# A change to a kernel

A Trainium2 kernel in raw Bass. Each change is traced through the code before it is run; then its result is given, and at the end why.

## The inputs

From the reference program:

~~~python
D_MODEL = 1024
BATCH = 1
SEQ = 512
DEPTH = 1
DEC_BATCH = 1
DEC_SEQ = 64
PAST_LEN = 512
CHUNK = 64
MIX_WIDTH = D_MODEL
R_WIDTH = MIX_WIDTH // 2
R_HEAD = 64
R_HEADS = R_WIDTH // R_HEAD
DECAY_LORA = 64
AAA_LORA = 64
GATE_LORA = 128
R_PROJ = 3 * R_WIDTH + DECAY_LORA + AAA_LORA + GATE_LORA
R_GN_EPS = R_HEAD * 1e-5
M_WIDTH = MIX_WIDTH - R_WIDTH
M_HEADDIM = 64
M_HEADS = M_WIDTH // M_HEADDIM
M_GROUPS = 2
M_STATE = 64
CONV_W = 4
CONV_DIM = M_WIDTH + 2 * M_GROUPS * M_STATE
M_PROJ = M_WIDTH + CONV_DIM + M_HEADS
IN_PROJ = R_PROJ + M_PROJ
N_KEYS = 128
N_EXPERTS = N_KEYS * N_KEYS
P_HEADS = 8
P_QDIM = 256
P_TOPK = 16
PEER_BLOCK = 256
NORM_EPS = 1e-6
kernel_name = 'hymba_rwkv7_mamba2_peer_stream_step'
~~~

The reference program's inputs, by name, type and shape:

~~~text
x_prompt: float32 [1, 512, 1024]
x_sample: float32 [1, 64, 1024]
state_rwkv_shift: float32 [1, 1, 1792]
state_rwkv_wkv: float32 [1, 1, 8, 64, 64]
state_mamba_conv: float32 [1, 1, 3, 768]
state_mamba_ssm: float32 [1, 1, 8, 64, 64]
norm1_w: float32 [1, 1024]
w_in: float32 [1, 1024, 3080]
rwkv_mu: float32 [1, 1792]
rwkv_w0: float32 [1, 512]
rwkv_w2: float32 [1, 64, 512]
rwkv_a0: float32 [1, 512]
rwkv_a2: float32 [1, 64, 512]
rwkv_g2: float32 [1, 128, 512]
rwkv_k_k: float32 [1, 512]
rwkv_k_a: float32 [1, 512]
rwkv_r_k: float32 [1, 8, 64]
rwkv_ln_w: float32 [1, 512]
rwkv_ln_b: float32 [1, 512]
mamba_conv_w: float32 [1, 4, 768]
mamba_conv_b: float32 [1, 768]
mamba_dt_bias: float32 [1, 8]
mamba_A_log: float32 [1, 8]
mamba_D: float32 [1, 8]
mamba_norm_w: float32 [1, 512]
w_out: float32 [1, 1024, 1024]
norm2_w: float32 [1, 1024]
peer_w_q: float32 [1, 1024, 2048]
peer_sub_keys: float32 [1, 2, 128, 128]
peer_u: float32 [1, 16384, 1024]
peer_v: float32 [1, 16384, 1024]
final_norm_w: float32 [1024]
~~~

## The kernel

This version passes the check below. Parts that the changes do not touch are left out, as marked.

~~~python
from collections import namedtuple
from contextlib import ExitStack
import numpy as np
import concourse.bass as bass
from concourse import mybir
F32 = mybir.dt.float32
F32R = mybir.dt.float32r
U32 = mybir.dt.uint32
ALU = mybir.AluOpType
ACT = mybir.ActivationFunctionType
AX_X = mybir.AxisListType.X
P = 128
D_MODEL = 1024
SEQ = 512
DEC_SEQ = 64
TOK = SEQ + DEC_SEQ
HALF = TOK // 2
DT = D_MODEL // P
R_WIDTH = 512
M_WIDTH = 512
HEADS = 8
HD = 64
R_PROJ = 1792
CONV_DIM = 768
CONV_W = 4
RT = R_PROJ // P
XT_ = CONV_DIM // P
ZT = M_WIDTH // P
NCT = RT + XT_ + ZT + 1
# ... lines 30 to 33 left out
NORM_EPS = 1e-6
# ... lines 35 to 41 left out
NT = len(TILES)
LEVELS = 6
HALF_T = 64
JJ = 4
# ... lines 46 to 51 stand in the diff
KEY4, KEY5 = NH * JJ, NH * JJ + AHEAD4
FETCH = 256
C_ID, C_ONE, C_TRI, C_REV, C_DINC, C_DEXC = (P * n for n in range(6))
C_MS = P * 6
# ... lines 56 to 58 left out
def shape_constants():
# ... lines 60 to 63 left out
    c[:, C_ONE:C_ONE + P] = 1
# ... lines 65 to 73 left out
    for n in range(LEVELS):
        b = 1 << n
        low = (s // (2 * b) == t // (2 * b)) & (s // b > t // b)
        c[:, C_LEV + HALF_T * n:C_LEV + HALF_T * (n + 1)] = (low | (s == t)) if n else low
        if n == 0:
            high = (s // 2 == t // 2) & (t > s)
            c[:, C_LTB:C_LTB + HALF_T] = high
# ... lines 81 to 85 left out
def three_products(pe, out, ah, al, bh, bl, first, last):
    pe.matmul(out, ah, bh, start=first, stop=False)
    pe.matmul(out, ah, bl, start=False, stop=False)
    return pe.matmul(out, al, bh, start=False, stop=last)
class Acts:
    def __init__(self, core, ctx, name, x=None):
        self.x = core.sb(name + "_x", [P, DT, TOK], ctx=ctx) if x is None else x
        self.hi = core.sb(name + "_hi", [P, DT, TOK], F32R, ctx=ctx)
        self.lo = core.sb(name + "_lo", [P, DT, TOK], F32R, ctx=ctx)
class Core:
    def __init__(self, nc, ctx, a):
        self.nc, self.ctx, self.a = nc, ctx, a
        self.psum = ctx.enter_context(nc.psum_tensor("banks", [P, 8, 512], F32))
# ... lines 99 to 104 stand in the diff
    def sb(self, name, shape, dt=F32, ctx=None):
        return (ctx or self.ctx).enter_context(self.nc.sbuf_tensor(name, shape, dt))
    def sem(self, name):
        return self.ctx.enter_context(self.nc.semaphore(name))
    def bank(self, n):
        return self.psum[:, n % 8, :]
class Chain:
    def __init__(self, sem):
        self.sem, self.n = sem, 0
    def on(self, eng):
        self.eng = eng
        return self
    def __call__(self, ins):
        ins.then_inc(self.sem, 1)
        self.n += 1
# ... lines 120 to 130 stand in the diff
        self.done = core.sem(name + "_done")
        self.taken = core.sem(name + "_taken")
    def load(self, sp, c):
        if c >= 3:
            sp.wait_ge(self.low, c - 2)
# ... lines 136 to 164 stand in the diff
        self.core, self.which, self.halves, self.b = core, which, halves, bank
        self.sq = core.sb(name + "_sq", [P, 2, TOK], ctx=ctx) if sq is None else sq
        self.ctx, self.name = ctx, name
        self.ny = 2 if halves else DT
# ... lines 169 to 175 stand in the diff
        self.root = core.sb(name + "_root", [P, TOK], ctx=ctx)
        self.inv = core.sb(name + "_inv", [P, TOK], ctx=ctx)
        self.y = core.sb(name + "_y", [P, self.ny, TOK], ctx=ctx)
    def act_squares(self, act, ready=None):
        for dt in range(DT):
            if ready is not None:
                act.wait_ge(*ready(dt))
            if dt >= 2:
                act.wait_ge(self.summed, self.b8 + dt - 1)
            act.activation(self.sq[:, dt % 2, :], self.acts.x[:, dt, :], ACT.Square).then_inc(self.squared, 1)
    def pe_sums(self, pe):
        for dt in range(DT):
            pe.wait_ge(self.squared, self.b8 + dt + 1)
            for half in range(2):
                ins = pe.matmul(self.core.psum[:, self.b + half, 0:HALF], self.core.ones[:, :],
                                self.sq[:, dt % 2, half * HALF:(half + 1) * HALF],
# ... lines 192 to 198 stand in the diff
            act.wait_ge(self.scaled, self.b9 + dt + 2)
            act.activation(self.acts.hi[:, dt, :], self.y[:, dt % 2, :], ACT.Copy).then_inc(self.high, 1)
    def dve(self, dve):
        dve.wait_ge(self.summed, self.b8 + DT)
        for half in range(2):
# ... lines 204 to 210 stand in the diff
            if dt < DT:
                if dt >= self.ny:
                    dve.wait_ge(self.low, self.b8 + dt - 1)
                dve.scalar_tensor_tensor(out=self.y[:, dt % self.ny, :], in0=self.acts.x[:, dt, :],
                                         scalar=self.core.norms[:, self.which, dt:dt + 1],
                                         in1=self.inv[:, :], op0=ALU.mult, op1=ALU.mult).then_inc(self.scaled, 1)
            if self.halves and dt:
                dve.wait_ge(self.high, self.b8 + dt)
                dve.tensor_tensor(self.acts.lo[:, dt - 1, :], self.y[:, (dt - 1) % 2, :],
                                  self.acts.hi[:, dt - 1, :].bitcast(F32), ALU.subtract).then_inc(self.low, 1)
class MixParams:
    def __init__(self, core, ctx):
        self.cst = core.sb("shape_constants", [P, C_N], ctx=ctx)
        self.rows = core.sb("param_rows", [P, 8, R_WIDTH], ctx=ctx)
        self.heads_row = core.sb("mamba_D", [P, HEADS], ctx=ctx)
        self.w2 = core.sb("w2", [P, R_WIDTH], ctx=ctx)
        self.g2 = core.sb("g2", [P, R_WIDTH], ctx=ctx)
        self.loaded = core.sem("mix_params_in")
    def load(self, sp, a):
        for dst, src in ((self.cst[:, :], a["consts"]), (self.rows[:, :, :], a["rows"]),
                         (self.heads_row[:, :], a["mamba_D"]), (self.w2[:, :], a["w2"]), (self.g2[:, :], a["g2"])):
            sp.dma_start(dst, src).then_inc(self.loaded, 16)
class TileRows:
    def __init__(self, core, ctx):
        self.pm = core.sb("pm_in", [P, 2, RT, P], ctx=ctx)
        self.xbc = core.sb("xbc_in", [P, 2, XT_, P], ctx=ctx)
        self.z = core.sb("z_in", [P, 2, ZT, P], ctx=ctx)
        self.dt = core.sb("dt_in", [8, 2, 2, P], ctx=ctx)
        self.pm_in = [core.sem(f"tile_pm_in{n}") for n in range(2)]
        self.mamba_in = [core.sem(f"tile_mamba_in{n}") for n in range(2)]
# ... lines 241 to 247 left out
    def load_z(self, sp, a, i):
        tok, T, rc, xc = TILES[i]
        sp.dma_start(self.z[:, i % 2, :, 0:T], a["z"][:, :, tok:tok + T]).then_inc(self.mamba_in[i % 2], 16)
def project_in(core, following, tiles):
# ... lines 252 to 259 stand in the diff
        tmp = core.sb("tmp1", [P, 2, XWIN], ctx=ctx)
        par = core.sb("par1", [P, 3 * RT + XT_ * (CONV_W + 1 + CONV_W - 1)], ctx=ctx)
        mu, shift_in, = par[:, 0:RT], par[:, RT:2 * RT]
        cw = par[:, 3 * RT:3 * RT + XT_ * CONV_W].rearrange("p (x k) -> p x k", k=CONV_W)
        cb = par[:, 3 * RT + XT_ * CONV_W:3 * RT + XT_ * (CONV_W + 1)]
        cst = par[:, 3 * RT + XT_ * (CONV_W + 1):].rearrange("p (x k) -> p x k", k=CONV_W - 1)
        shift_out = core.sb("shift_out", [P, RT, 2], ctx=ctx)
        conv_out = core.sb("conv_out", [P, XT_, 2, CONV_W - 1], ctx=ctx)
# ... lines 268 to 274 stand in the diff
        mixed = core.sem("row_mixed")
        conved = core.sem("row_conved")
        tails = core.sem("tails_copied")
        silued = core.sem("row_silued")
        dtc = core.sem("dt_act")
        dtv = core.sem("dt_dve")
        stored = core.sem("tails_stored")
        sent = [core.sem(f"row_sent{n}") for n in range(3)]
# ... lines 283 to 294 stand in the diff
                sp.dma_start(dtp[:, 0:2], a["dtp"]).then_inc(par_in, 16)
                gemm.load(sp, 3)
                for c in range(NCT - 1):
                    if c + 4 < NCT:
                        gemm.load(sp, c + 4)
                    if c == 2:
                        following.load(sp, a)
# ... lines 302 to 307 left out
                    else:
                        sp.wait_ge(gemm.taken, c + 2)
# ... lines 310 to 314 left out
                    if c in (RT // 2 + 3, RT + 3):
                        for n in range(c - 6, c - 3):
                            sp.wait_ge(sent[n % 3], 16 * (n // 3 + 1))
                        tiles.load_pm(sp, a, 0, slice(c - 3 - RT // 2, c - 3))
# ... lines 319 to 324 left out
                    if c == NCT - 3:
                        for n in range(RT + XT_ - 3, RT + XT_):
                            sp.wait_ge(sent[n % 3], 16 * (n // 3 + 1))
                        tiles.load_xbc_dt(sp, a, 0)
                for n in range(3):
# ... lines 330 to 335 stand in the diff
                    gemm.split_low(pool, c)
# ... lines 337 to 355 stand in the diff
                link(act.activation(dtp[:, 2:3], dtp[:, 1:2], ACT.Exp))
                def silu(x):
                    act.wait_ge(conved, x + 1)
                    row_free(RT + x)
                    act.activation(out[:, (RT + x) % 3, :], tmp[:, 1, :], ACT.Silu, bias=cb[:, x:x + 1]).then_inc(silued, 1)
                for c in range(-1, NCT - 1):
                    act.wait_ge(gemm.done, c + 2)
                    a0, a1 = gemm.out(c + 1, 0), gemm.out(c + 1, 1)
                    n1 = SEQ - HALF
                    if c < 0:
                        act.activation(dts[:, 0, 0:HALF], a0[0:8, :], ACT.Identity, bias=dtp[:, 0:1]).then_inc(dtc, 1)
# ... lines 367 to 373 stand in the diff
                    elif c < RT:
                        if c >= 2:
                            act.wait_ge(mixed, c - 1)
                        row = pr[:, c % 2, :]
                        act.activation(row[:, SEQ + 1:SEQ + 2], shift_in[:, c:c + 1], ACT.Copy)
                        act.activation(row[:, 1:1 + HALF], a0, ACT.Copy)
                        act.activation(row[:, 1 + HALF:1 + SEQ], a1[:, 0:n1], ACT.Copy)
                        act.activation(row[:, SEQ + 2:], a1[:, n1:], ACT.Copy).then_inc(gemm.taken, 1)
                    elif c < RT + XT_:
# ... lines 383 to 387 left out
                        act.activation(row[:, g + SEQ:g + SEQ + g], cst[:, x, :], ACT.Copy)
                        act.activation(row[:, g:g + HALF], a0, ACT.Copy)
                        act.activation(row[:, g + HALF:g + SEQ], a1[:, 0:n1], ACT.Copy)
                        act.activation(row[:, g + SEQ + g:], a1[:, n1:], ACT.Copy).then_inc(gemm.taken, 1)
                        if x >= 1:
                            silu(x - 1)
                    else:
                        if c == RT + XT_:
                            silu(XT_ - 1)
# ... lines 397 to 411 stand in the diff
                        link(dve.tensor_scalar(dts[:, 0, :], dts[:, 0, :], 0.0, None, ALU.max))
                        link(dve.tensor_tensor(dto[:, 0, :], dts[:, 0, :], dts[:, 1, :], ALU.add))
                        dve.tensor_scalar(dto[:, 1, :], dto[:, 0, :], dtp[:, 2:3], -1.0, ALU.mult, ALU.mult).then_inc(dtv, 1)
                    dve.wait_ge(gemm.taken, c + 2)
                    row = pr[:, c % 2, :]
                    link(dve.tensor_tensor(tmp[:, 0, 0:RWIN], row[:, 0:RWIN], row[:, 1:], ALU.subtract))
# ... lines 418 to 423 left out
                for x in range(XT_):
                    c = RT + x
                    dve.wait_ge(gemm.taken, c + 2)
# ... lines 427 to 480 left out
class Banks:
    def __init__(self, core, jobs):
        self.core = core
        self.done = core.sem("banks_done")
        self.taken = {"act": core.sem("banks_taken_act"), "dve": core.sem("banks_taken_dve")}
        self.number, self.order, count = {}, [], {"act": 0, "dve": 0}
        for n, (name, i, taker) in enumerate(jobs):
            count[taker] += 1
            self.number[name, i] = n
            self.order.append((self.taken[taker], count[taker]))
    def start(self, pe, name, i):
        n = self.number[name, i]
        if n >= 8:
            pe.wait_ge(*self.order[n - 8])
        return self.core.bank(n)
    def finish(self, ins):
        ins.then_inc(self.done, 1)
    def get(self, eng, name, i):
        n = self.number[name, i]
        eng.wait_ge(self.done, n + 1)
        return self.core.bank(n)
    def took(self, ins, name, i):
        ins.then_inc(self.order[self.number[name, i]][0], 1)
    def wait_taken(self, eng, name, i):
        eng.wait_ge(*self.order[self.number[name, i]])
def mix(core, params, rows_of_tile, om):
    nc, a = core.nc, core.a
    with ExitStack() as ctx:
        def sb(name, *shape, dt=F32):
            return core.sb(name, list(shape), dt, ctx)
# ... lines 511 to 523 left out
        mT, inv = m_inv[:, :, 0], m_inv[:, :, 1:3]
# ... lines 525 to 553 left out
        zeroed = core.sem("states_zeroed")
# ... lines 555 to 614 left out
        with nc.Block() as block:
            @block.sync
            def _(sp):
                def load(i):
                    for n in range(2):
                        rows_of_tile.load_pm(sp, a, i, slice(n * RT // 2, (n + 1) * RT // 2))
                    rows_of_tile.load_xbc_dt(sp, a, i)
                    rows_of_tile.load_z(sp, a, i)
# ... lines 623 to 636 left out
            def _(pe):
# ... lines 638 to 652 left out
                def a1(i, tok, T, rc, xc):
# ... lines 654 to 666 left out
                    if i == 0:
                        pe.wait_ge(zeroed, 4)
# ... lines 669 to 729 left out
                def b1(i, tok, T, rc, xc):
# ... lines 731 to 740 left out
                    if T == P:
                        lo, hi = slice(0, HALF_T), slice(HALF_T, P)
# ... lines 743 to 795 left out
                def join(i, tok, T, rc, xc):
                    lo, hi = slice(0, HALF_T), slice(HALF_T, P)
# ... lines 798 to 809 left out
                def b5(i, tok, T, rc, xc):
# ... lines 811 to 813 left out
                    cols = [slice(h * HD, (h + 1) * HD) for h in range(HEADS)]
# ... lines 815 to 872 left out
            def _(act):
# ... lines 874 to 896 left out
                def a2(i, tok, T, rc, xc):
                    o = b.get(act, "cinc", i)
                    o3 = o[0:T, :].rearrange("p (h d) -> p h d", d=HD)
                    act.activation(eneg[0:T], o3, ACT.Exp, scale=-1.0).then_inc(exps, 1)
# ... lines 901 to 908 left out
                    act.activation(small[0:T, 1, :], small[0:T, 0, :], ACT.Sqrt).then_inc(knorm, 1)
# ... lines 910 to 932 left out
                def join(i, tok, T, rc, xc):
                    lo, hi = slice(0, HALF_T), slice(HALF_T, P)
# ... lines 935 to 938 left out
                def level(n):
                    def run(i, tok, T, rc, xc):
# ... lines 941 to 945 left out
                        if n == 4:
                            act.wait_ge(mnorm_in, i + 1)
                            act.activation(msmall[0:T, 3, 0:2], msmall[0:T, 2, 0:2], ACT.Sqrt).then_inc(mnorm, 1)
# ... lines 949 to 956 left out
                def c2(i, tok, T, rc, xc):
                    act.wait_ge(gnorm_in, i + 1)
                    act.activation(small_b[0:T, 5, :], small_b[0:T, 4, :], ACT.Sqrt).then_inc(gnorm, 1)
# ... lines 960 to 964 left out
            def _(pool):
                pool.memset(st[:, 0, :, :], 0.0).then_inc(zeroed, 1)
                pool.memset(ht[:, 0, :, :], 0.0).then_inc(zeroed, 1)
                pool.memset(s0d[:], 0.0).then_inc(zeroed, 1)
                pool.memset(xt[:], 0.0).then_inc(zeroed, 1)
# ... lines 970 to 1023 left out
            def _(dve):
                link = core.chains["dve"].on(dve)
                dve.wait_ge(par_in, 5 * 16)
                dve.wait_ge(zeroed, 4)
# ... lines 1028 to 1097 left out
                def b1(i, tok, T, rc, xc):
# ... lines 1099 to 1103 left out
                    for e in range(2):
                        in_blocks(f"m{e}", i, T, inv[0:T, e, 0], C_LEV)
                    for e in range(2):
                        o = b.get(dve, f"ab{e}", i)[0:T, 0:4 * HALF_T].rearrange("p (q t) -> p q t", t=HALF_T)
                        TT(mT[0:T, e], o, block_mask(C_MSB, T), ALU.mult).then_inc(first_masked, 1)
                        b.took(TT(inv[0:T, e, 1], o, block_mask(C_LTB, T), ALU.mult), f"ab{e}", i)
# ... lines 1110 to 1121 left out
                def level(n):
                    def run(i, tok, T, rc, xc):
                        for e in range(2):
                            in_blocks(f"q{n}{e}", i, T, pq[0:T, e], C_LEV + n * HALF_T)
                        if n == 4:
# ... lines 1127 to 1129 left out
                            TS(msmall[0:T, 2, 0:2], msmall[0:T, 1, 0:2], 1.0 / 256, NORM_EPS, ALU.mult,
                               ALU.add).then_inc(mnorm_in, 1)
                        if n == 5:
                            dve.wait_ge(mnorm, i + 1)
                            dve.reciprocal(msmall[0:T, 1, 0:2], msmall[0:T, 3, 0:2]).then_inc(yinv, 1)
# ... lines 1135 to 1149 left out
                def b5(i, tok, T, rc, xc):
                    o = b.get(dve, "s", i)[:, 0:4 * HD]
                    dve.wait_ge(s0d_rdy, 2 * (i + 1))
                    for e in range(2):
                        es = slice(e * HD, (e + 1) * HD)
# ... lines 1155 to 1158 left out
                def c1(i, tok, T, rc, xc):
# ... lines 1160 to 1164 left out
                    link(TT(os_[0:T], os_[0:T], per_head(small_b[0:T, 1, :], T), ALU.subtract))
# ... lines 1166 to 1168 left out
                def c3(i, tok, T, rc, xc):
                    dve.wait_ge(gnorm, i + 1)
                    dve.reciprocal(small_b[0:T, 6, :], small_b[0:T, 5, :]).then_inc(ginv, 1)
                    if i == NT - 1:
                        scale_outputs(dve, link, i, T)
                run_parts({"A1": a1, "A2": a2, "A2b": a2b, "A3": a3, "A4": a4, "A5": a5, "Y1": y1, "Y2": y2, "Y3": y3, "B1": b1, "S1": s1, "S2": s2, "B5": b5, "C1": c1, "C3": c3,
                           **{f"L{n}": level(n) for n in range(1, LEVELS)}})
def project_out(core, acts, norm, following):
    nc, a = core.nc, core.a
# ... lines 1178 to 1184 stand in the diff
            def _(sp):
                gemm.load(sp, 0)
                gemm.load(sp, 1)
# ... lines 1188 to 1194 stand in the diff
                    following.load(sp, c)
            @block.gpsimd
            def _(pool):
                for c in range(DT):
# ... lines 1199 to 1202 left out
            def _(pe):
                for c in range(DT):
                    gemm.multiply(pe, c, ready=(low, 0) if c == 0 else None)
                norm.pe_sums(pe)
            @block.scalar
            def _(act):
                for dt in range(DT):
                    if dt == 2:
                        gemm.split_high(act, 0)
                    act.activation(acts.hi[:, dt, :], om[:, dt, :], ACT.Copy).then_inc(high, 1)
                for c in range(1, DT):
                    gemm.split_high(act, c)
                for c in range(2):
                    following.split_high(act, c)
                norm.act_squares(act, ready=lambda dt: (gemm.taken, dt + 1))
            @block.vector
            def _(dve):
                for dt in range(DT):
                    dve.wait_ge(high, dt + 1)
# ... lines 1222 to 1228 stand in the diff
                        ins = dve.tensor_tensor(x, gemm.out(c, half), x, ALU.add)
                        ins.then_inc((added, gemm.taken)[half], 1)
                dve.wait_ge(gemm.taken, DT)
def route_jobs(nq):
    jobs, h = [], 0
    for c in range(nq):
        for _ in range(4 if c == 4 else 2 if c > 4 else 0):
# ... lines 1236 to 1239 left out
def route(core, norm, gemm, jobs, sel, numbers, keys, gelu, gelu_sent, sel_out):
    nc, a = core.nc, core.a
    with ExitStack() as ctx:
        def sb(name, *shape, dt=F32):
            return core.sb(name, list(shape), dt, ctx)
        NC = 2 * P_HEADS
        job_of_q = {n: j for j, (kind, n) in enumerate(jobs) if kind == "q"}
# ... lines 1247 to 1267 left out
        ranked, zeroed = core.sem("ranked"), core.sem("scores_zeroed")
# ... lines 1269 to 1272 left out
        def sp_route(sp, spread):
# ... lines 1274 to 1276 left out
            def send(j):
                kind, n = jobs[j]
                if kind == "hidden":
                    sp.wait_ge(gemm.taken, j + 1)
                    sp.dma_start(a["hidden"][n], gelu[:, n % 2, :]).then_inc(gelu_sent[n % 2], 16)
            LAG = 4
            for j in range(len(jobs)):
                if j >= 3:
                    gemm.load(sp, j)
# ... lines 1286 to 1289 left out
        def pool_route(pool, spread):
            pool.memset(sc[:, :, NT - 1, :], 0.0).then_inc(zeroed, 1)
# ... lines 1292 to 1300 left out
        def pe_route(pe, spread):
            def scores(c):
                pe.wait_ge(gemm.taken, job_of_q[c] + 1)
                if c >= 2:
                    pe.wait_ge(s_taken, c - 1)
                for n, (tok, T, _, _) in enumerate(TILES):
                    bank = core.bank(4 + 2 * (c % 2) + n // 4)
# ... lines 1308 to 1327 left out
        def act_route(act, spread):
            def take_scores(c):
                act.wait_ge(s_done, c + 1)
                act.wait_ge(zeroed, 1)
                if c >= 2:
                    act.wait_ge(ranked, c - 1)
                bank = core.bank(4 + 2 * (c % 2))
                act.activation(sc[:, c % 2, 0:4, :], bank.rearrange("p (n k) -> p n k", n=4), ACT.Copy)
                bank = core.bank(5 + 2 * (c % 2))
                act.activation(sc[0:DEC_SEQ, c % 2, 4, :], bank[0:DEC_SEQ, 0:P], ACT.Copy).then_inc(s_taken, 1)
# ... lines 1338 to 1340 left out
            def take_picks():
                for n, (tok, T, _, _) in enumerate(TILES):
                    act.wait_ge(turned, n + 1)
                    act.activation(sel[:, :, tok:tok + T],
                                   core.psum[:, 4 + n % 4, 0:3 * P].rearrange("p (k t) -> p k t", k=3)[:, :, 0:T],
                                   ACT.Copy).then_inc(sel_out, 1)
            norm.act_root(act)
            norm.act_high(act)
            for j, (kind, n) in enumerate(jobs):
# ... lines 1350 to 1355 left out
                act.wait_ge(gemm.done, j + 1)
                if kind == "q":
# ... lines 1358 to 1360 left out
                    act.activation(qT[:, n % 2, HALF:], gemm.out(j, 1), ACT.Copy).then_inc(gemm.taken, 1)
                else:
# ... lines 1363 to 1365 left out
                    act.activation(gelu[:, n % 2, HALF:], gemm.out(j, 1), ACT.Gelu).then_inc(gemm.taken, 1)
# ... lines 1367 to 1370 left out
        def dve_route(dve, spread):
# ... lines 1372 to 1404 left out
            for h in range(P_HEADS):
# ... lines 1406 to 1424 left out
                dve.tensor_tensor(tv[:, h % 2], tv[:, h % 2], gsum[:, :, 1:2].broadcast_to([P, NT, TOPK]),
                                  ALU.subtract).then_inc(e_in, 1)
# ... lines 1427 to 1431 left out
class U:
    def __init__(self, core, ctx):
        self.dram = core.a["u"]
        self.raw = core.sb("u_raw", [P, 2, 2, DT * P], ctx=ctx)
        self.hi = core.sb("u_high", [P, 2, DT * P], F32R, ctx=ctx)
        self.lo = core.sb("u_low", [P, 2, DT * P], F32R, ctx=ctx)
        self.loaded = [core.sem(f"u_in{n}") for n in range(2)]
        self.high, self.low = core.sem("u_high_done"), core.sem("u_low_done")
    def load(self, sp, g, s):
        sp.dma_start(self.raw[:, s], self.dram[bass.ds(g * JJ + 2 * s, 2)].rearrange(
            "c p n -> p c n")).then_inc(self.loaded[s], 16)
    def split_high(self, act, g, jj):
        act.wait_ge(self.loaded[jj // 2], g * 16 + 16)
        act.activation(self.hi[:, jj % 2], self.raw[:, jj // 2, jj % 2], ACT.Copy).then_inc(self.high, 1)
    def split_low(self, pool, g, jj):
        pool.wait_ge(self.high, g * JJ + jj + 1)
        pool.tensor_tensor(self.lo[:, jj % 2], self.raw[:, jj // 2, jj % 2], self.hi[:, jj % 2].bitcast(F32),
                           ALU.subtract).then_inc(self.low, 1)
def spread_gates(core, acts, u, sel, iota, gelu, gelu_sent_ahead, sel_out, gemm):
    nc, a = core.nc, core.a
    with ExitStack() as ctx:
# ... lines 1453 to 1468 left out
        TAKE = {4: (0, 0), 8: (0, 1), 12: (1, 0), 15: (1, 1)}
        SPLIT = {2: (1, 0), 9: (0, 1)}
        DTS = 4 * DT // PER
# ... lines 1472 to 1480 left out
        def first_load(sp):
            for s in range(2):
                sp.dma_start(u.raw[:, s, 0], a["u"][KEY5 + s]).then_inc(u_in[s], 16)
        def sp_spread(sp):
# ... lines 1485 to 1497 left out
            def load_first_keys():
                sp.wait_ge(u_low, 2 * steps + 1)
                sp.dma_start(u.raw[:, 0, 0], a["u"][0]).then_inc(u_in[0], 16)
                sp.dma_start(u.raw[:, 0, 1], a["u"][1]).then_inc(u.loaded[0], 16)
# ... lines 1502 to 1515 left out
        def low(pool, it, s):
            pool.wait_ge(u_high, it * 2 + s + 1)
            pool.tensor_tensor(ul[:, s], u.raw[:, s, 0], uh[:, s].bitcast(F32), ALU.subtract).then_inc(u_low, 1)
# ... lines 1519 to 1521 left out
        def pool_spread(pool):
# ... lines 1523 to 1526 left out
            pool.sem_inc(u.low, 1)
            u.split_low(pool, 0, 1)
        def pe_spread(pe):
            pe.sem_inc(hid_done, 4)
            pe.wait_ge(sel_out, NT)
            with pe.Fori(0, steps) as it:
                for g in range(PER):
                    s, half, dt0 = g * DTS // (2 * DT), g * DTS // DT % 2, g * DTS % DT
                    if dt0 == 0:
                        pe.wait_ge(u_low, it * 2 + s + 1 + 2)
                        pe.wait_ge(gelu_done, it * 4 + 2 * s + half + 1)
                    cols = slice(half * HALF, (half + 1) * HALF)
# ... lines 1539 to 1544 left out
                    if g == 0:
                        pe.wait_ge(gemm.taken, gemm.count)
# ... lines 1547 to 1553 left out
        def split(act, it, s):
            act.wait_ge(u_in[s], 16 * it + 16)
            act.wait_ge(hid_done, it * 4 + 2 * s + 2)
            act.activation(uh[:, s], u.raw[:, s, 0], ACT.Copy).then_inc(u_high, 1)
# ... lines 1558 to 1563 left out
        def first_high(act):
            act.wait_ge(u_in[0], 16)
            act.activation(uh[:, 0], u.raw[:, 0, 0], ACT.Copy).then_inc(u_high, 1)
# ... lines 1567 to 1575 left out
        def act_spread(act):
            def step(it, last):
                for g in range(PER):
# ... lines 1579 to 1587 left out
                    act.activation(stage[:, b, :, r * FOUR:(r + 1) * FOUR, :], src, ACT.Copy).then_inc(staged, 1)
                    if g in TAKE:
                        s, half = TAKE[g]
                        act.wait_ge(hid_done, it * 4 + 2 * s + half + 1 + 4)
# ... lines 1592 to 1603 left out
            act.sem_inc(u.high, 1)
# ... lines 1605 to 1651 left out
def experts(core, acts, u, route, spread, following):
    nc, a = core.nc, core.a
    with ExitStack() as ctx:
        def sb(name, *shape, dt=F32):
            return core.sb(name, list(shape), dt, ctx)
        OUTS = 2 * DT
        QW = D_MODEL // 4
        wh, wl = sb("w_high", P, 2, JJ, TOK, dt=F32R), sb("w_low", P, 2, JJ, TOK, dt=F32R)
# ... lines 1660 to 1676 left out
        def groups(whole, loaded, before=None, after=None, align=None):
# ... lines 1678 to 1700 left out
        def sp_whole(sp, g, par, first, last):
            for s in range(2):
                if not first:
                    sp.wait_ge(u.low, (g - 1) * JJ + 2 * s + 2)
# ... lines 1705 to 1725 left out
        def split_v_high(act, g, q):
            act.wait_ge(v_in[q], g * 16 + 16)
            act.wait_ge(out_done, g * OUTS + 4 * q + 4 + OUTS)
            act.activation(vh[:, q], v_raw[:, q], ACT.Copy).then_inc(v_high, 1)
        def split_v_low(dve, g, q):
            dve.wait_ge(v_high, g * 4 + q + 1)
            dve.tensor_tensor(vl[:, q], v_raw[:, q], vh[:, q].bitcast(F32), ALU.subtract).then_inc(v_low, 1)
        def hidden(pe, g):
            for jj in range(JJ):
                n = g * JJ + jj
                pe.wait_ge(u.low, n + 1)
                pe.wait_ge(gelu_done, n + 1)
                for half in range(2):
                    o = core.psum[:, 2 * (jj % 2) + half, 0:HALF]
                    cols = slice(half * HALF, (half + 1) * HALF)
# ... lines 1741 to 1745 left out
        def out(pe, g, par):
            for k in range(OUTS):
                dt, half, q = k // 2, k % 2, k // 4
                if k % 4 == 0:
                    pe.wait_ge(v_low, g * 4 + q + 1)
                pe.wait_ge(out_added, g * OUTS + k + 1)
                o = core.psum[:, 4 + k % 4, 0:HALF]
                for jj in range(JJ):
                    if k == 0:
                        pe.wait_ge(w_low, g * JJ + jj + 1 + 2)
                    w = slice(jj * QW + dt % 2 * P, jj * QW + dt % 2 * P + P)
                    cols = slice(half * HALF, (half + 1) * HALF)
                    ins = three_products(pe, o, vh[:, q, w], vl[:, q, w], wh[:, par, jj, cols],
                                         wl[:, par, jj, cols], jj == 0, jj == JJ - 1)
                ins.then_inc(out_done, 1)
# ... lines 1761 to 1766 left out
        def gated_high(act, g, par, jj):
# ... lines 1768 to 1770 left out
            act.activation(wh[:, par, jj, :], prod[:, jj % 2, :], ACT.Copy).then_inc(w_high, 1)
# ... lines 1772 to 1798 left out
        def gated_low(dve, g, par, jj):
            dve.wait_ge(w_high, g * JJ + jj + 1)
            dve.tensor_tensor(wl[:, par, jj, :], prod[:, jj % 2, :], wh[:, par, jj, :].bitcast(F32),
                              ALU.subtract).then_inc(w_low, 1)
# ... lines 1803 to 1816 left out
        def add_out(dve, g, q):
            for k in range(4 * q, 4 * q + 4):
                x = acts.x[:, k // 2, (k % 2) * HALF:(k % 2 + 1) * HALF]
                dve.wait_ge(out_done, g * OUTS + k + 1 + O2)
                dve.tensor_tensor(x, core.psum[:, 4 + k % 4, 0:HALF], x, ALU.add).then_inc(out_added, 1)
        norm = Norm(core, following, "n3", acts, 2, False, 0, sq=prod)
# ... lines 1823 to 1846 left out
        with nc.Block() as block:
            @block.sync
            def _(sp):
                groups(sp_whole, sp_loaded, sp_before)(sp)
            @block.gpsimd
            def _(pool):
# ... lines 1853 to 1860 left out
            def _(pe):
# ... lines 1862 to 1865 left out
            def _(act):
                groups(act_whole, act_loaded, act_before, act_after)(act)
            @block.vector
            def _(dve):
                groups(dve_whole, dve_loaded, dve_before, dve_after)(dve)
        return norm
def finish(core, norm):
# ... lines 1873 to 1875 left out
    with nc.Block() as block:
        @block.sync
        def _(sp):
            for dt in range(DT):
                sp.wait_ge(norm.scaled, norm.b9 + dt + 2)
                sp.dma_start(a["y"][:, dt, :], norm.y[:, dt, :]).then_inc(stored, 16)
            sp.wait_ge(stored, 16 * DT)
        @block.scalar
        def _(act):
            norm.act_root(act)
        @block.vector
        def _(dve):
            norm.dve(dve)
def build(nc, a):
    with ExitStack() as ctx:
        core = Core(nc, ctx, a)
# ... lines 1892 to 1897 left out
        acts = Acts(core, ctx, "res", x)
        u = U(core, ctx)
        with ExitStack() as inner:
# ... lines 1901 to 1905 left out
            with ExitStack() as both:
                jobs = route_jobs(2 * P_HEADS)
                tiles = [a["w_q"][n] if kind == "q" else a["u"][KEY4 + n] for kind, n in jobs]
                norm = Norm(core, both, "n2", acts, 1, True, 4)
# ... lines 1910 to 1914 left out
        norm = experts(core, acts, u, routing, spread, ctx)
# ... lines 1916 to 1924 left out
def lay_out(inp):
# ... lines 1926 to 1936 left out
    w_in = f["w_in"][0]
    z0, x0, d0 = R_PROJ, R_PROJ + M_WIDTH, R_PROJ + M_WIDTH + CONV_DIM
    pad = np.zeros((D_MODEL, P - HEADS), w_in.dtype)
    w_in = np.concatenate([w_in[:, :R_PROJ], w_in[:, x0:d0], w_in[:, z0:x0], w_in[:, d0:], pad], 1)
# ... lines 1941 to 1984 left out
~~~

## The check

Each version is built for the chip and then run in the instruction-level simulator with its race detector on. The run must end, and the outputs must be finite and agree with the reference within bounds. A version can fail by a data race, a semaphore race, a deadlock, NaN or inf, wrong values, a read of memory that it has not written, or a refusal by the build. The simulator fills memory that was never written with NaN and refuses most reads of bytes that still belong to an earlier tile.

## Change 1, to the kernel above

~~~diff
--- before.py
+++ after.py
@@ -46,6 +46,7 @@
 NG = N_KEYS // JJ
 TB = 32
 G_STEPS = TOK // (2 * TB)
+EARLY = 3
 AHEAD5 = 2 * G_STEPS
 AHEAD4 = 38
 NH = NG - (AHEAD4 + AHEAD5) // JJ
@@ -99,6 +100,8 @@
         self.ident = self.sb("ident", [P, P])
         self.ones = self.sb("ones", [P, P])
         self.norms = self.sb("norms", [P, 3, DT])
+        self.eps = self.sb("norm_eps", [P, 1])
+        self.x_in = [self.sem(f"x_in{n}") for n in range(4)]
         self.norm_sems = [self.sem("norm_" + n) for n in
                           ("squared", "summed", "meaned", "rooted", "scaled", "high", "low")]
         self.chains = {name: Chain(self.sem(name + "_chain")) for name in ("pe", "act", "pool", "dve")}
@@ -120,11 +123,12 @@
         self.eng.wait_ge(self.sem, self.n)
 class Gemm:
     def __init__(self, core, ctx, name, acts, count, dram, banks=(0, 1, 2, 3)):
+        self.ring = len(banks) // 2
         self.acts = acts
         self.core, self.count, self.dram, self.banks = core, count, dram, banks
         self.raw = core.sb(name + "_raw", [P, 3, DT * P], ctx=ctx)
-        self.wh = core.sb(name + "_wh", [P, 2, DT * P], F32R, ctx=ctx)
-        self.wl = core.sb(name + "_wl", [P, 2, DT * P], F32R, ctx=ctx)
+        self.wh = core.sb(name + "_wh", [P, self.ring, DT * P], F32R, ctx=ctx)
+        self.wl = core.sb(name + "_wl", [P, self.ring, DT * P], F32R, ctx=ctx)
         self.loaded = [core.sem(f"{name}_loaded{n}") for n in range(3)]
         self.high = core.sem(name + "_high")
         self.low = core.sem(name + "_low")
@@ -136,29 +140,90 @@
         sp.dma_start(self.raw[:, c % 3, :], self.dram[c]).then_inc(self.loaded[c % 3], 16)
     def split_high(self, act, c):
         act.wait_ge(self.loaded[c % 3], 16 * (c // 3 + 1))
-        if c >= 2:
-            act.wait_ge(self.done, c - 1)
-        act.activation(self.wh[:, c % 2, :], self.raw[:, c % 3, :], ACT.Copy).then_inc(self.high, 1)
+        if c >= self.ring:
+            act.wait_ge(self.done, c - self.ring + 1)
+        act.activation(self.wh[:, c % self.ring, :], self.raw[:, c % 3, :], ACT.Copy).then_inc(self.high, 1)
     def split_low(self, pool, c):
         pool.wait_ge(self.high, c + 1)
-        pool.tensor_tensor(self.wl[:, c % 2, :], self.raw[:, c % 3, :],
-                           self.wh[:, c % 2, :].bitcast(F32), ALU.subtract).then_inc(self.low, 1)
+        pool.tensor_tensor(self.wl[:, c % self.ring, :], self.raw[:, c % 3, :],
+                           self.wh[:, c % self.ring, :].bitcast(F32), ALU.subtract).then_inc(self.low, 1)
     def multiply(self, pe, c, ready=None):
+        self.can_multiply(pe, c)
+        if ready is None:
+            for half in range(2):
+                for dt in range(DT):
+                    ins = self.product(pe, c, half, dt)
+        else:
+            for dt in range(DT):
+                pe.wait_ge(ready[0], ready[1] + dt + 1)
+                for half in range(2):
+                    ins = self.product(pe, c, half, dt)
+        ins.then_inc(self.done, 1)
+    def multiply_half(self, pe, c, half, norm=None):
+        if half == 0:
+            self.can_multiply(pe, c)
+        for dt in range(DT):
+            if norm:
+                pe.wait_ge(norm.low, norm.b16 + half * DT + dt + 1)
+            ins = self.product(pe, c, half, dt)
+        if half:
+            ins.then_inc(self.done, 1)
+    def can_multiply(self, pe, c):
         pe.wait_ge(self.low, c + 1)
-        if c >= 2:
-            pe.wait_ge(self.taken, c - 1)
-        halves, dts = range(2), range(DT)
-        order = [(half, dt) for half in halves for dt in dts] if ready is None else [
-            (half, dt) for dt in dts for half in halves]
-        for half, dt in order:
-            if ready is not None and half == 0:
-                pe.wait_ge(ready[0], ready[1] + dt + 1)
-            cols, w = slice(half * HALF, (half + 1) * HALF), slice(dt * P, (dt + 1) * P)
-            ins = three_products(pe, self.out(c, half), self.wh[:, c % 2, w], self.wl[:, c % 2, w],
-                                 self.acts.hi[:, dt, cols], self.acts.lo[:, dt, cols], dt == 0, dt == DT - 1)
-        ins.then_inc(self.done, 1)
+        if c >= self.ring:
+            pe.wait_ge(self.taken, c - self.ring + 1)
+    def product(self, pe, c, half, dt):
+        cols, w = slice(half * HALF, (half + 1) * HALF), slice(dt * P, (dt + 1) * P)
+        return three_products(pe, self.out(c, half), self.wh[:, c % self.ring, w], self.wl[:, c % self.ring, w],
+                              self.acts.hi[:, dt, cols], self.acts.lo[:, dt, cols], dt == 0, dt == DT - 1)
     def out(self, c, half):
-        return self.core.psum[:, self.banks[2 * (c % 2) + half], 0:HALF]
+        return self.core.psum[:, self.banks[2 * (c % self.ring) + half], 0:HALF]
+class HalfNorm:
+    def __init__(self, core, ctx, name, acts, which, bank):
+        self.core, self.acts, self.which, self.b = core, acts, which, bank
+        self.sq = core.sb(name + "_sq", [P, 4, HALF], ctx=ctx)
+        self.root = core.sb(name + "_root", [P, 2, HALF], ctx=ctx)
+        self.inv = core.sb(name + "_inv", [P, 2, HALF], ctx=ctx)
+        self.y = core.sb(name + "_y", [P, 4, HALF], ctx=ctx)
+        self.squared, self.summed, _, self.rooted, self.scaled, self.high, self.low = core.norm_sems
+        self.b16, self.b18, self.b2 = which * 2 * DT, which * 2 * (DT + 1), which * 2
+    def x(self, half, dt):
+        return self.acts.x[:, dt, half * HALF:(half + 1) * HALF]
+    def act_square(self, act, half, dt):
+        n = half * DT + dt
+        if n >= 4:
+            act.wait_ge(self.summed, self.b16 + n - 3)
+        act.activation(self.sq[:, n % 4], self.x(half, dt), ACT.Square).then_inc(self.squared, 1)
+    def pe_sum(self, pe, half, dt):
+        n = half * DT + dt
+        pe.wait_ge(self.squared, self.b16 + n + 1)
+        pe.matmul(self.core.psum[:, self.b + half, 0:HALF], self.core.ones[:, :], self.sq[:, n % 4],
+                  start=dt == 0, stop=dt == DT - 1).then_inc(self.summed, 1)
+    def act_root(self, act, half):
+        act.wait_ge(self.summed, self.b16 + (half + 1) * DT)
+        act.activation(self.root[:, half], self.core.psum[:, self.b + half, 0:HALF], ACT.Sqrt,
+                       bias=self.core.eps[:, 0:1], scale=1.0 / D_MODEL).then_inc(self.rooted, 1)
+    def act_high(self, act, half, dt):
+        act.wait_ge(self.scaled, self.b18 + half * (DT + 1) + dt + 2)
+        act.activation(self.acts.hi[:, dt, half * HALF:(half + 1) * HALF], self.y[:, (half * DT + dt) % 4],
+                       ACT.Copy).then_inc(self.high, 1)
+    def dve_half(self, dve, half):
+        b = half * DT
+        dve.wait_ge(self.rooted, self.b2 + half + 1)
+        dve.reciprocal(self.inv[:, half], self.root[:, half]).then_inc(self.scaled, 1)
+        dve.wait_ge(self.scaled, self.b18 + half * (DT + 1) + 1)
+        for dt in range(DT + 1):
+            if dt < DT:
+                if b + dt >= 4:
+                    dve.wait_ge(self.low, self.b16 + b + dt - 3)
+                dve.scalar_tensor_tensor(out=self.y[:, (b + dt) % 4], in0=self.x(half, dt),
+                                         scalar=self.core.norms[:, self.which, dt:dt + 1], in1=self.inv[:, half],
+                                         op0=ALU.mult, op1=ALU.mult).then_inc(self.scaled, 1)
+            if dt:
+                dve.wait_ge(self.high, self.b16 + b + dt)
+                dve.tensor_tensor(self.acts.lo[:, dt - 1, half * HALF:(half + 1) * HALF], self.y[:, (b + dt - 1) % 4],
+                                  self.acts.hi[:, dt - 1, half * HALF:(half + 1) * HALF].bitcast(F32),
+                                  ALU.subtract).then_inc(self.low, 1)
 class Norm:
     def __init__(self, core, ctx, name, acts, which, halves, bank, sq=None):
         self.acts = acts
@@ -169,7 +234,7 @@
         if halves:
             self.make_room()
         self.squared, self.summed, self.meaned, self.rooted, self.scaled, self.high, self.low = core.norm_sems
-        self.b8, self.b9 = which * DT, which * (DT + 1)
+        self.b8, self.b9 = (which + 1) * DT, (which + 1) * (DT + 1)
     def make_room(self):
         core, ctx, name = self.core, self.ctx, self.name
         self.mean = core.sb(name + "_mean", [P, TOK], ctx=ctx)
@@ -192,7 +257,7 @@
                                 start=dt == 0, stop=dt == DT - 1)
             ins.then_inc(self.summed, 1)
     def act_root(self, act):
-        act.wait_ge(self.meaned, 2 * (self.which + 1))
+        act.wait_ge(self.meaned, 2 * self.which)
         act.activation(self.root[:, :], self.mean[:, :], ACT.Sqrt).then_inc(self.rooted, 1)
     def act_high(self, act):
         for dt in range(DT):
@@ -204,7 +269,7 @@
             cols = slice(half * HALF, (half + 1) * HALF)
             dve.tensor_scalar(self.mean[:, cols], self.core.psum[:, self.b + half, 0:HALF],
                               1.0 / D_MODEL, NORM_EPS, ALU.mult, ALU.add).then_inc(self.meaned, 1)
-        dve.wait_ge(self.rooted, self.which + 1)
+        dve.wait_ge(self.rooted, self.which + 2)
         dve.reciprocal(self.inv[:, :], self.root[:, :]).then_inc(self.scaled, 1)
         dve.wait_ge(self.scaled, self.b9 + 1)
         for dt in range(DT + 1):
@@ -252,8 +317,9 @@
     nc, a = core.nc, core.a
     with ExitStack() as ctx:
         acts = Acts(core, ctx, "in")
-        norm = Norm(core, ctx, "n1", acts, 0, True, 4)
-        gemm = Gemm(core, ctx, "in", acts, NCT, [a["w_in"][c] for c in (NCT - 1, *range(NCT - 1))])
+        norm = HalfNorm(core, ctx, "n1", acts, 0, 4)
+        gemm = Gemm(core, ctx, "in", acts, NCT, [a["w_in"][c] for c in (NCT - 1, *range(NCT - 1))],
+                    banks=(0, 1, 2, 3, 6, 7))
         out = core.sb("row_out", [P, 3, XWIN], ctx=ctx)
         pr = core.sb("pr", [P, 2, RWIN + 1], ctx=ctx)
         px = core.sb("px", [P, 2, XWIN + CONV_W - 1], ctx=ctx)
@@ -268,7 +334,6 @@
         dtp = core.sb("dtp", [8, 4], ctx=ctx)
         dts = core.sb("dts", [8, 3, TOK], ctx=ctx)
         dto = core.sb("dt_out", [8, 2, TOK], ctx=ctx)
-        x_in = [core.sem(f"x_in{n}") for n in range(4)]
         ones_in, norms_in = core.sem("ones_in"), core.sem("norms_in")
         par_in = core.sem("par_in")
         zeroed = core.sem("pads_zeroed")
@@ -283,12 +348,17 @@
         with nc.Block() as block:
             @block.sync
             def _(sp):
-                for n in range(4):
-                    sp.dma_start(acts.x[:, 2 * n:2 * n + 2, :], a["x"][:, 2 * n:2 * n + 2]).then_inc(x_in[n], 16)
-                    if n == 0:
-                        sp.dma_start(core.ones[:, :], a["consts"][:, C_ONE:C_ONE + P]).then_inc(ones_in, 16)
-                sp.dma_start(core.norms[:, :, :], a["norms"]).then_inc(norms_in, 16)
-                for c in range(3):
+                for half in range(2):
+                    cols = slice(half * HALF, (half + 1) * HALF)
+                    for n in range(4):
+                        sp.dma_start(acts.x[:, 2 * n:2 * n + 2, cols], a["x"][:, 2 * n:2 * n + 2, cols]).then_inc(
+                            core.x_in[n], 16)
+                        if half == 0 and n == 0:
+                            sp.dma_start(core.ones[:, :], a["consts"][:, C_ONE:C_ONE + P]).then_inc(ones_in, 16)
+                    if half == 0:
+                        gemm.load(sp, 0)
+                        sp.dma_start(core.norms[:, :, :], a["norms"]).then_inc(norms_in, 16)
+                for c in range(1, 3):
                     gemm.load(sp, c)
                 sp.dma_start(core.ident[:, :], a["consts"][:, C_ID:C_ID + P]).then_inc(par_in, 16)
                 sp.dma_start(par[:, :], a["par1"]).then_inc(par_in, 16)
@@ -330,6 +400,7 @@
                     sp.wait_ge(sent[n], 16 * ((NCT - 1) // 3))
             @block.gpsimd
             def _(pool):
+                pool.memset(core.eps[:, :], NORM_EPS).then_inc(zeroed, 1)
                 pool.memset(pr[:, :, 0:1], 0.0).then_inc(zeroed, 1)
                 pool.memset(px[:, :, 0:CONV_W - 1], 0.0).then_inc(zeroed, 1)
                 for c in range(NCT):
@@ -337,19 +408,39 @@
             @block.tensor
             def _(pe):
                 pe.wait_ge(ones_in, 16)
-                norm.pe_sums(pe)
-                for c in range(NCT):
-                    gemm.multiply(pe, c, ready=(norm.low, norm.b8) if c == 0 else None)
+                for half in range(2):
+                    for dt in range(DT):
+                        norm.pe_sum(pe, half, dt)
+                for half in range(2):
+                    for c in range(EARLY):
+                        gemm.multiply_half(pe, c, half, norm if c == 0 else None)
+                for c in range(EARLY, NCT):
+                    gemm.multiply(pe, c)
             @block.scalar
             def _(act):
                 link = core.chains["act"].on(act)
-                norm.act_squares(act, ready=lambda dt: (x_in[dt // 2], 16))
-                norm.act_root(act)
-                gemm.split_high(act, 0)
-                gemm.split_high(act, 1)
-                norm.act_high(act)
+                act.wait_ge(zeroed, 1)
+                act.activation(norm.root[:, 0, 0:1], core.eps[:, 0:1], ACT.Sqrt)
+                for half in range(2):
+                    for dt in range(DT):
+                        act.wait_ge(core.x_in[dt // 2], 16 * (half + 1))
+                        norm.act_square(act, half, dt)
+                        if half and dt == 3:
+                            norm.act_root(act, 0)
+                    if half == 0:
+                        gemm.split_high(act, 0)
+                for dt in range(DT):
+                    norm.act_high(act, 0, dt)
+                    if dt == 2:
+                        gemm.split_high(act, 1)
+                    if dt == 4:
+                        norm.act_root(act, 1)
+                    if dt == 6:
+                        gemm.split_high(act, 2)
+                for dt in range(DT):
+                    norm.act_high(act, 1, dt)
                 act.wait_ge(par_in, 48)
-                act.wait_ge(zeroed, 2)
+                act.wait_ge(zeroed, 3)
                 def row_free(c):
                     if c >= 3:
                         act.wait_ge(sent[c % 3], 16 * (c // 3))
@@ -367,7 +458,7 @@
                         act.activation(dts[:, 0, HALF:], a1[0:8, :], ACT.Identity, bias=dtp[:, 0:1]).then_inc(gemm.taken, 1)
                         act.wait_ge(dtc, 1)
                         act.wait_ge(gemm.taken, 1)
-                        gemm.split_high(act, 2)
+                        gemm.split_high(act, 3)
                         link(act.activation(dts[:, 1, :], dts[:, 0, :], ACT.Abs))
                         link(act.activation(dts[:, 2, :], dts[:, 1, :], ACT.Exp, scale=-1.0))
                         act.activation(dts[:, 1, :], dts[:, 2, :], ACT.Ln, bias=1.0).then_inc(dtc, 1)
@@ -397,15 +488,16 @@
                         row_free(c)
                         act.activation(out[:, c % 3, 0:HALF], a0, ACT.Silu)
                         act.activation(out[:, c % 3, HALF:TOK], a1, ACT.Silu).then_inc(gemm.taken, 1)
-                    if 0 <= c < NCT - 3:
-                        gemm.split_high(act, c + 3)
+                    if 0 <= c < NCT - 4:
+                        gemm.split_high(act, c + 4)
             @block.vector
             def _(dve):
                 link = core.chains["dve"].on(dve)
                 dve.wait_ge(norms_in, 16)
-                norm.dve(dve)
+                for half in range(2):
+                    norm.dve_half(dve, half)
                 dve.wait_ge(par_in, 48)
-                dve.wait_ge(zeroed, 2)
+                dve.wait_ge(zeroed, 3)
                 for c in range(RT):
                     if c == 2:
                         dve.wait_ge(dtc, 2)
@@ -1178,7 +1270,6 @@
     with ExitStack() as ctx:
         gemm = Gemm(core, ctx, "wout", acts, DT, a["w_out"])
         om = acts.x
-        x_in = [core.sem(f"res_in{n}") for n in range(4)]
         high, low, added = core.sem("o_high"), core.sem("o_low"), core.sem("res_added")
         with nc.Block() as block:
             @block.sync
@@ -1188,7 +1279,7 @@
                 gemm.load(sp, 2)
                 for n in range(4):
                     sp.wait_ge(low, 2 * n + 2)
-                    sp.dma_start(acts.x[:, 2 * n:2 * n + 2, :], a["x"][:, 2 * n:2 * n + 2]).then_inc(x_in[n], 16)
+                    sp.dma_start(acts.x[:, 2 * n:2 * n + 2, :], a["x"][:, 2 * n:2 * n + 2]).then_inc(core.x_in[n], 16)
                 for c in range(3, DT):
                     gemm.load(sp, c)
                 for c in range(3):
@@ -1222,7 +1313,7 @@
                     dve.tensor_tensor(acts.lo[:, dt, :], om[:, dt, :], acts.hi[:, dt, :].bitcast(F32),
                                       ALU.subtract).then_inc(low, 1)
                 for c in range(DT):
-                    dve.wait_ge(x_in[c // 2], 16)
+                    dve.wait_ge(core.x_in[c // 2], 48)
                     dve.wait_ge(gemm.done, c + 1)
                     for half in range(2):
                         x = acts.x[:, c, half * HALF:(half + 1) * HALF]
~~~

### Trace

1. Inventory of the diff, in order.
- Constants: `EARLY = 3`.
- Core: `eps` [P,1], and four `x_in` semaphores that now live for the whole kernel.
- Gemm: `ring` replaces 2 for `wh`, `wl`, `done`, `taken` and banks; new `multiply_half`, `can_multiply`, `product`.
- HalfNorm: new, on 288-column halves, with `sq` and `y` rings of 4 and banks 4 and 5.
- Norm: bases `b8`, `b9` and the `meaned` and `rooted` waits shift.
- project_in: HalfNorm, six banks, x loaded in two halves on the same `x_in[n]`, `eps` memset, split order moved, `zeroed` waits 3.
- project_out: local `x_in` removed; waits for 48 on `core.x_in`.

2. Do the shared norm counters still line up? The half norm adds 16 to `squared`, `summed`, `high` and `low`, 2 to `rooted`, 18 to `scaled` and 0 to `meaned`. For n2 (`which`=1), `b8`=16, `b9`=18, `meaned`>=2 and `rooted`>=3 fit. For n3, `b8`=24, `b9`=27, `meaned`>=4 and `rooted`>=4 fit. The counts agree.

3. Space. Gemm: raw, wh, wl 3*12288 = 36864 B. Acts 55296, HalfNorm 13824, core 1124. The row buffers, taking XWIN=579 and RWIN=577 from the slices, come to 33012. MixParams is near 26144 if C_N is about 1408, and TileRows 26624. That is 192888. If the residual `x` (18432) is already allocated, the sum is 211320 against the about 212,800 usable. The allocation lines and C_N are left out; on these figures it fits, narrowly.

4. Banks: does ring 3 meet the norm? `out(c)` uses 0/1, 2/3, 6/7 for c%3 = 0, 1, 2, and the sums use 4 and 5. For c=3, `taken`>=1 frees banks 0/1, and `split_high(3)` needs `done`>=1. For c=24, `taken`>=22 means chunk 21 is out. Each half of a chunk has its own bank, so the interleaved start flags in `multiply_half` clear nothing of each other. Other Gemms keep the default four banks, ring 2.

5. New operands. `core.eps` is memset first on Pool and ACT takes `zeroed`>=1 before reading it; later memsets only raise the count behind it in queue order. A [P,1] bias is a legal ACT operand. The dummy Sqrt writes `root[:,0,0:1]`, and `act_root(0)` rewrites it after `summed`>=8. That count depends on eight later squares on ACT's strict FIFO, through PE, so the rewrite is ordered.

6. Could the early phase stall? ACT runs half 0 squares; square n=4 wants `summed`>=1, which PE gives after square 0. `act_root(0)` comes after square 11 and wants `summed`>=8. DVE: `rooted`>=1, reciprocal gives `scaled`=1, y for dt=0..; at dt=4 it wants `low`>=1, given in trip dt=1. ACT `act_high(0,0)` wants `scaled`>=2. `split_high(1)` and `split_high(2)` need only loads 1 and 2. `act_root(1)` wants `summed`=16, and PE has all squares by then. Half 1, dt=0: `scaled` >= 9+0+2 = 11, reached by the second reciprocal (10) plus the first y (11). PE's half 1 of c=0 waits `low`>=9. Nothing waits in a circle.

7. Does the y ring hold? y slot (b+dt)%4 is rewritten after `low` >= b+dt-3, so the low part of dt-4 is done, which itself waited for its high part. Closed.

8. Steady loop: ACT trip c now runs `split_high(c+4)`, needing load c+4, which SP issues at the top of its trip c. SP's trip c-1 waits at most on row work of c-1. In the conv region `silu(x-1)` stands before that split in the ACT trip, so a row can leave first. At c=20 the last split is 24. The left-out SP lines 302 to 314 are not guessed at; no cycle is visible.

9. The x loads. SP issues, with no wait in between, `for half in range(2)`, `for n in range(4)`, each `.then_inc(core.x_in[n], 16)`. So `x_in[0]` gets 16 from half 0 and 16 from half 1. ACT does `act.wait_ge(core.x_in[dt // 2], 16 * (half + 1))`: 16 for half 0, 32 for half 1. Is anything between the two DMAs on one semaphore? Between them stand only the other x loads, `ones`, `gemm.load(sp, 0)` (c<3, so no wait) and norms. Nothing makes the half 1 DMA wait until ACT has seen 16, or until the half 0 DMA is complete.

10. What can meet `x_in[0]`>=16? The Trainium skill's DMA page says that a DMA's 16 are posted by engines that finish independently, that completion is not FIFO per issuing engine, and that two DMAs in flight sharing one semaphore let a wait for the first be filled by the second's early increments. Here 16 can be reached by some engines of half 0 and some of half 1. The square for half 0 would then read columns 0..287 of partitions not yet landed. Does the SP queue order save it? It does not: issue order on SP is not completion order.

11. Is this habit already in the unchanged code? `Gemm.load` of c>=3 reuses `loaded[c % 3]` only after `low`>=c-2, so the earlier load has been awaited. `par_in` is awaited only at its total, 48. The old `x_in[n]` had one DMA each. The intermediate wait of 16 with two outstanding increments is therefore new.

12. project_out's 48: the two earlier DMAs per semaphore were awaited at 32 on ACT, and the Block has ended, so only the third can meet 48. The dropped local semaphores take no other wait with them.

13. Weighing. Counters, banks and the wait order close. The fault is the wait at 16 on each `core.x_in[n]`, which either of two unordered DMAs can help satisfy; it stands on every schedule as a missing order and is met first, at the start of project_in. The same gap could also be named a data race on `acts.x`, but the ambiguous wait is its cause. The forecast is a semaphore race. What could still make it pass is a check that takes two DMAs of one queue as ordered.

Verdict before the run: it fails with a semaphore race (chance of passing: 20 in 100).

### Result

The version failed with a semaphore race.

~~~text
SemaphoreRace: Activation (I-1546) waits for semaphore $100 x_in0 >= 16, which can be met by SP (I-52) (incremented it to 16) and also by SP (I-59) (incremented it to 32): on hardware the wait may pass after either.
~~~

## Trying a fix

Steps 9 and 10 found it: SP's I-52 and I-59 are the half 0 and half 1 x loads on `x_in0`, and Activation's I-1546 is the wait at 16. One repair is one semaphore per load in flight; `x_in1` to `x_in3` share the slip.

~~~diff
--- before.py
+++ after.py
@@ -102,5 +102,5 @@
         self.norms = self.sb("norms", [P, 3, DT])
         self.eps = self.sb("norm_eps", [P, 1])
-        self.x_in = [self.sem(f"x_in{n}") for n in range(4)]
+        self.x_in = [self.sem(f"x_in{n}") for n in range(8)]
         self.norm_sems = [self.sem("norm_" + n) for n in
                           ("squared", "summed", "meaned", "rooted", "scaled", "high", "low")]
@@ -353,5 +353,5 @@
                     for n in range(4):
                         sp.dma_start(acts.x[:, 2 * n:2 * n + 2, cols], a["x"][:, 2 * n:2 * n + 2, cols]).then_inc(
-                            core.x_in[n], 16)
+                            core.x_in[4 * half + n], 16)
                         if half == 0 and n == 0:
                             sp.dma_start(core.ones[:, :], a["consts"][:, C_ONE:C_ONE + P]).then_inc(ones_in, 16)
@@ -424,5 +424,5 @@
                 for half in range(2):
                     for dt in range(DT):
-                        act.wait_ge(core.x_in[dt // 2], 16 * (half + 1))
+                        act.wait_ge(core.x_in[4 * half + dt // 2], 16)
                         norm.act_square(act, half, dt)
                         if half and dt == 3:
@@ -1314,5 +1314,5 @@
                                       ALU.subtract).then_inc(low, 1)
                 for c in range(DT):
-                    dve.wait_ge(core.x_in[c // 2], 48)
+                    dve.wait_ge(core.x_in[c // 2], 32)
                     dve.wait_ge(gemm.done, c + 1)
                     for half in range(2):
~~~

Each wait at 16 now has a single DMA that can meet it. `project_out` reuses the first four semaphores, so its count becomes 32, and their first load was awaited in an earlier Block. Eight semaphores equal the two old sets of four, so the semaphore limit should hold. The loads stay free of new waits. What remains is a fault that the first one hid, in the new rings or the left-out lines; the printed counts close. Chance of passing: 86 in 100.

The patched version passed the check.

The run confirms that one semaphore per x load removes the ambiguous wait and that the count of 32 in `project_out` holds; the patched version was not run on a chip. The patch cures the fault and keeps both halves in flight. It gives up four semaphores against change 1. A wait on SP before each half 1 load, for the half 0 load on the same semaphore, would also order them, at the cost of the overlap of those two.

## Why change 1 failed

When several DMAs share one semaphore, a wait is sound only if each increment it does not count is ordered after the wait, or after the increments it counts. The DMA issued second for each x semaphore was ordered after neither, since SP issues it with no wait in between, and issue order on SP is not completion order. The message names the two increments that can meet the wait; the Trainium skill's DMA page describes the same hazard for two DMAs in flight on one semaphore and reports stale reads seen on trn2. Before the change, each x semaphore took one DMA.

The trace in hindsight. The forecast was right. Steps 9 and 10 decided it, and they hold. Step 11 rightly set this apart from `Gemm.load`, which awaits the earlier load before reusing its semaphore. Step 3's total rests on left-out allocations and an assumed C_N. Step 4's "Other Gemms keep the default four banks" is printed only for project_out; route's construction is left out. Step 8 leans on left-out SP lines. The patched version keeps the ring of three, the bank list, the norm bases and the split order, so in the simulator the doubts over banks and waiting in a circle are settled.

To carry over. When several DMAs share one semaphore, as when a load is split, check every wait below the semaphore's total: each increment that the wait does not count must be ordered after the wait, or after the increments that it counts.
